# A change to a kernel

A Trainium2 kernel in raw Bass. Each change is traced through the code before it is run; then its result is given, and at the end why.

## The inputs

From the reference program:

~~~python
D_MODEL = 1024
BATCH = 1
SEQ = 256
DEPTH = 2
HEAD_DIM = 64
CHUNK = 64
FOX_HEADS = 4
FOX_BLOCK = 128
GLA_HEADS = 4
GLA_LOWRANK = 16
GLA_TAU = 16.0
RET_HEADS = 4
ROPE_THETA = 10000.0
SSD_HEADS = 8
SSD_GROUPS = 2
SSD_STATE = 64
SSD_CONV = 4
SSD_INNER = SSD_HEADS * HEAD_DIM
SSD_CONV_CH = SSD_INNER + 2 * SSD_GROUPS * SSD_STATE
FOX_W = FOX_HEADS * HEAD_DIM
GLA_W = GLA_HEADS * HEAD_DIM
RET_W = RET_HEADS * HEAD_DIM
N_BRANCH = 4
FFN_HIDDEN = ((8 * D_MODEL + 3 * 256 - 1) // (3 * 256)) * 256
NORM_EPS = 1e-6
IN_SPLITS = (FOX_W, FOX_W, FOX_W, FOX_HEADS,
             GLA_W, GLA_W, GLA_W, GLA_LOWRANK, GLA_W,
             RET_W, RET_W, RET_W, RET_W,
             SSD_INNER, SSD_CONV_CH, SSD_HEADS,
             N_BRANCH * D_MODEL)
N_IN = sum(IN_SPLITS)
N_BRANCHES = 4
BRANCH_WIDTH = D_MODEL // N_BRANCHES
MOBA_HEADS = 4
MOBA_HEAD_DIM = BRANCH_WIDTH // MOBA_HEADS
MOBA_BLOCK = 256
MOBA_TOPK = 3
Q_BLOCK = 128
CONV_WIDTH = 3
DIFF_HEADS = 4
def setup_inputs(seed=0):
    out = dict(first_inputs(seed))
    for name, value in second_inputs(seed + 1).items():
        if name != "x":
            out[name + "_2"] = value
    return out
def setup_inputs(seed=0):
    import zlib
    import numpy as np
    out = dict(_drawn_inputs(seed))
    spreads = {}
    factors = {'fox_qn': 3.825,
     'fox_kn': 5.695,
     'gla_norm': 2.858,
     'ret_norm': 2.851,
     'ssd_conv_b': 3.059,
     'diff_lambda_2': 2.89,
     'ssd_norm': 2.985,
     'diff_subln_g_2': 3.668,
     'pool_scale_2': 2.999,
     'ffn_norm_g_2': 2.861}
    for name, (base, spread) in spreads.items():
        noise = np.random.default_rng([zlib.crc32(name.encode()), seed]).standard_normal(out[name].shape)
        drawn = base * np.exp(spread * noise) if base else spread * noise
        out[name] = jnp.asarray(drawn.astype(out[name].dtype))
    for name, factor in factors.items():
        out[name] = (out[name] * factor).astype(out[name].dtype)
    return out
~~~

## The kernel

This version passes the check below. Parts that the changes do not touch are left out, as marked.

~~~python
import math
from contextlib import ExitStack
import numpy as np
import concourse.bass as bass
from concourse import mybir
F32 = mybir.dt.float32
F32R = mybir.dt.float32r
I32 = mybir.dt.int32
U32 = mybir.dt.uint32
U16 = mybir.dt.uint16
ALU = mybir.AluOpType
ACT = mybir.ActivationFunctionType
AX = mybir.AxisListType.X
P = 128
D = 1024
S = 256
KT = D // P
NT = S // P
L1 = 2
# ... lines 20 to 26 left out
FB = 256
# ... lines 28 to 56 left out
    at = 0
# ... lines 58 to 62 left out
    return np.eye(P, dtype=np.float32)
# ... lines 64 to 79 left out
def parameter_block(v):
# ... lines 81 to 89 left out
    half = lambda m: np.concatenate([twice(m), none(1)], 2)
# ... lines 91 to 100 left out
    at, out = 0, []
# ... lines 102 to 164 left out
G2 = {
    5: [(f"as{h}", [h]) for h in range(4)],
    8: [("pl", [0])], 9: [(("yT", 2), [2])], 10: [("dqk", [0, 1])], 11: [(("yT", 0), [2])], 12: [(f"ds{i}", [i]) for i in range(4)], 14: [("dt0", [0]), ("dt1", [1])], 15: [("do0", [2])], 16: [("dy0", [2])],
# ... lines 168 to 173 stand in the diff
def y_turn(k, i):
    return i + 1 if k[0] == "mix1" else 1 + sum(p < q for q in Y_AT if Y_AT[q] == i for p in Y_AT)
def pos_step(k, pos):
    return pos + (sum(p < pos for p in UP_AT) if k[0] == "mix2" else 0)
def up_step(br):
    return next(p for p in UP_AT if UP_AT[p] == br) + 1 + br
def program(nc, a, out, stop=99):
    ctx = ExitStack()
    with ctx:
# ... lines 183 to 188 left out
        def sb(name, shape, dtype=F32, at=None):
            size = int(np.prod(shape[1:])) * 4
            if at is None:
                at = top[0]
                top[0] += size + (-size) % 32
                assert top[0] <= base + room, (name, top[0] - base, room)
            return nc.alloc_sbuf_tensor_at(name, shape, dtype, offset=at)
# ... lines 196 to 204 left out
        g_at = top[0]
# ... lines 206 to 212 left out
        planes = sb("planes", [P, NT, 2 * FB], U16, at=u_at + 12288)
        planes_t = sb("planes_t", [P, NT, 4, P], U16, at=u_at + 14336)
# ... lines 215 to 224 left out
        mhi = sb("mhi", [P, KT, S], F32R, at=u_at + 4096)
        mlo = sb("mlo", [P, KT, S], F32R, at=u_at + 16384 + 4096)
        hrow = sb("hrow", [P, NT, D], at=g_at)
        rope_t = sb("rope_t", [P, 3, NT, 8, 32], at=g_at + 8192)
        sq = sb("sq", [P, NT, 512], at=g_at + 16384)
        fgain = sb("fgain", [P, D], at=g_at + 16384)
        NC = max(v[0] + v[1] for v in CST.values())
        cst = sb("cst", [P, NC])
        planes1 = sb("planes1", [P, NT, 2 * FB], U16, at=g_at + 10240)
        planes1_t = sb("planes1_t", [P, NT, 4, P], U16, at=g_at + 12288)
        kturn = sb("kturn", [P, 2, 2, S], at=g_at + 4096)
        eturn = sb("eturn", [P, 2, 2, P], at=g_at + 14336)
        def C(name, lo_=0, n=None):
            at, w = CST[name]
# ... lines 239 to 243 left out
        cols1, cols2, heads8, conv2, brow = (group(name, L1 * n).rearrange("p (l n) -> p l n", l=L1) for name, n in (
            ("cols1", 60), ("cols2", 25), ("heads8", 16), ("conv2", 6), ("brow", 12)))
        lam_in = group("lam_in", L1 * P).rearrange("p (l i n) -> p l i n", l=L1, i=4)
        posi = group("posi", NT).bitcast(I32)
        lam = sb("lam", [P, L1, 6])
# ... lines 249 to 253 left out
        wsm = sb("wsm", [P, L1, KT, 28])
# ... lines 255 to 349 left out
        bank = [ctx.enter_context(nc.psum_tensor(f"bank{i}", [P, 512], F32)) for i in range(8)]
# ... lines 351 to 358 left out
        free = [sem(f"bank_free{i}") for i in range(8)]
# ... lines 360 to 379 left out
        planes_out, planes_in = sem("planes_out"), [sem(f"planes_in{t}") for t in range(NT)]
        gturn_ready, glo_done = sem("gated_turned"), sem("gated_lo")
# ... lines 382 to 397 left out
        STEPS = dict(z_abs=1, z_log=1, decay=1, fox_ss=1, fox_rstd=1, fox_qn=1, z_hi=1, z_lo=1, rows_hi=1, kq_hi=8, kq_lo=5, y_turned=2, cb_lo=1, fox_exp=4, fox_p=4,
                     gla_prod=1, gla_p=4, gate_tanh=2, br_ss=3, br_rstd=3, y_gla=1, y_ret=1, rope=1, ret_decay=4,
# ... lines 400 to 406 stand in the diff
        uses, fulls = [0] * 8, [0] * 8
        USE, FULL, CH, FFB, HALF, TURN = {}, {}, {}, {}, {}, {}
        PLANE, SEND = {}, {}
        def plane(key, c):
            PLANE[key] = len(PLANE)
            SEND.setdefault(c, []).append(key)
        UPS = {}
        def gbank(n, t, k=None):
            return 2 * ((n + (k is not None and k[0] == "mix2")) % 2) + t
        def up_banks(k, n, br):
            if k[0] == "mix1":
# ... lines 418 to 421 left out
        def mbank(k, i):
            return (0, 1, X[0], X[1])[i] if k[0] == "mix1" else (X[2], X[3], X[0], X[1])[i]
# ... lines 424 to 445 left out
        for k in phases:
# ... lines 447 to 452 left out
            if k[0] in ("mix1", "mix2"):
                nb, groups, ny = (16, G1, 5) if k[0] == "mix1" else (13, G2, 4)
                for pos in range(2 * nb):
# ... lines 456 to 461 left out
                    if k[0] == "mix2" and pos in UP_AT:
# ... lines 463 to 466 left out
                if k[0] == "mix2":
                    for name, pos, n in TURNED2:
                        for i in range(n):
                            plane((k, name, i), c + pos_step(k, pos + i // NT + RAW - 1))
                if k[0] == "mix1":
                    for name, pos, n in TURNED1:
                        for i in range(n):
                            plane((k, name, i), c + pos + i // NT + RAW - 1)
                    for i in range(3, ny):
                        claim((k, "yT", i), X[i % 4])
                    for n in range(2):
                        for br in range(4):
                            claim((k, "up", n, br), *up_banks(k, n, br), streamed=True)
# ... lines 480 to 486 stand in the diff
                c += 2 * nb + ny + 4
                last_x = [(b, USE[(k, "out"), b] + 1) for b in range(4)]
# ... lines 489 to 532 left out
        def plane_no(k, j, t, it=0):
            return PLANE[k, "g", 0] + NT * j + t + 1 + 2 * NT * it
        def turned_no(k, name, i):
            return PLANE[k, name, i] + 1
        def yturn(i, j):
            return u[:, j, U1["gk" if i == 1 else "rk"]:U1["gk" if i == 1 else "rk"] + S]
        def plane_pair(key):
            n = PLANE[key] % NT
            a, b = {"mix1": (planes1, planes1_t), "mix2": (planes2, planes2_t)}.get(key[0][0], (planes, planes_t))
            return a[:, n], b[:, n]
        def use(key, b):
            return USE[key, b]
        def ev(key, b):
            return USE[key, b] + 1
        def fl(key, b):
            return FULL[key, b]
        def ybank(k, i):
            return X[i % 4] if k[0] == "mix1" else X[2] if i in (0, 2) else X[3]
        def yrow(k, kt, part):
            if k[0] == "mix2" and kt > 1:
# ... lines 553 to 589 left out
        def job_walk(eng, J, first, last, u0, tr, u1, dn, behind, late, after=lambda j: None):
# ... lines 591 to 628 left out
        def _(sp):
# ... lines 630 to 641 left out
            for c in range(END - 2):
# ... lines 643 to 646 left out
                else:
                    fetch(c, a["wdense"][c])
                    for key in SEND.get(c, ()):
                        rows, turned = plane_pair(key)
                        sp.wait_ge(planes_out, PLANE[key] + 1)
                        sp.dma_start_transpose(turned, rows).then_inc(planes_in[PLANE[key] % NT], 16)
# ... lines 653 to 679 left out
        def _(pe):
# ... lines 681 to 736 left out
            def transposes_to(key, b, srcs):
                pe.wait_ge(free[b], use(key, b))
                for i, src in enumerate(srcs):
                    last = tr(bank[b][:, i * P:(i + 1) * P], src)
                last.then_inc(full[b], 1)
# ... lines 742 to 927 left out
            def attend2(k, pos):
# ... lines 929 to 932 left out
                elif pos == 11:
                    pe.wait_ge(free[X[2]], use((k, "yT", 0), X[2]))
                    pe.wait_ge(gturn_ready, turned_no(k, "at", 5))
# ... lines 936 to 985 left out
            def mixer(k):
                c0, l = CH[k], k[1]
                first = k[0] == "mix1"
                nb, attend, ny = (16, attend1, 5) if first else (13, attend2, 4)
# ... lines 990 to 992 left out
                def branch_pair(br):
# ... lines 994 to 1000 left out
                    for n in range(2):
# ... lines 1002 to 1010 left out
                                mm(b, xl, hi[:, h, o:o + 512], start=False, stop=False)
                                last = mm(b, xh, lo[:, s, o:o + 512], start=False, stop=kk == 1)
# ... lines 1013 to 1020 stand in the diff
                        n, br, kt = branch_of(j)
                        banks, starts, ends = up_banks(k, n, br), j == 0 or branch_end(j - 1), branch_end(j)
# ... lines 1023 to 1045 left out
                for pos in range(2 * nb):
                    n, half = divmod(pos, 2)
# ... lines 1048 to 1069 left out
                if first:
                    ys = [U1["fq"], U1["gq"], U1["rq"], U1["xbc"], U1["xbc"] + 2 * P]
                    for i in range(3, ny):
# ... lines 1073 to 1076 left out
                c = c0 + 2 * nb + ny
                for b in range(4) if first else range(2):
                    pe.wait_ge(free[b], use((k, "out"), b))
                def other_columns():
# ... lines 1081 to 1087 stand in the diff
                              else other_columns if i == 0 and not first else lambda: None)
                    c += 1
            def feed_forward(k, J):
                c0 = CH[k]
                def up(j, it, c, half):
                    if j == 0:
                        for i in (2, 3) if half else (0,):
                            pe.wait_ge(free[X[i]], ev(("norm", k[1], k[0]), X[i]))
                    banks = [gbank(j, t) for t in range(NT)]
                    if half == 0:
                        for b in banks:
                            pe.wait_ge(free[b], use((k, "U", j), b) + it)
                    gemm_half(banks, c0 + c, 4 * half, half == 0, half == 1, it,
                              middle=(lambda: rest_of_norm(k)) if j == 0 and half == 0 else lambda: None)
# ... lines 1102 to 1136 left out
            def scatter(k, J, nj):
                last = nj - 1
                def turned():
# ... lines 1140 to 1142 left out
                    for t in range(NT):
                        done = tr(bank[b][:, t * P:t * P + P], pick_g[:, t, :])
                    done.then_inc(full[b], 1)
# ... lines 1146 to 1177 left out
            def expert_job(k, J, e, first, last):
                c0, per = CH[k] - 1, 3 * J
                def up(j, it, c, half):
# ... lines 1181 to 1183 left out
                    if j == 0:
                        pe.wait_ge(free[2 + half], ev((k, "gather"), 2 + half) + JU[2 + half] * e)
# ... lines 1186 to 1258 left out
        def _(act):
# ... lines 1260 to 1264 left out
            def go(dst, src, f, **kw):
                return nc.scalar.activation(dst, src, f, **kw)
            def conv(c, it=0, eo=0, per=0):
# ... lines 1268 to 1272 left out
                go(hi[:, c % HI, :], raw[:, c % RAW, :], ACT.Copy).then_inc(hi_ready, 1)
            def conv_first(i):
                act.wait_ge(first_in[i] if i < 3 else raw_full[0], 16)
                w = slice(512 * i, 512 * i + 512)
                go(hi[:, 0, w], raw[:, 0, w], ACT.Copy).then_inc(first_hi if i < 3 else hi_ready, 1)
            def round_narrow(l):
                if l == 0:
                    act.wait_ge(narrow_loaded, 16 * NNARROW)
                go(wsm_hi[:, :, :], wsm[:, l], ACT.Copy).then_inc(narrow_rounded, 1)
            def rsqrt(dst, src, n, eps, done):
                link(go(dst, src, ACT.Ln, scale=1.0 / n, bias=eps))
                go(dst, dst, ACT.Exp, scale=-0.5).then_inc(done, 1)
            def norm(k, n, ready):
# ... lines 1286 to 1305 left out
                if k[2] == "moe":
                    act.wait_ge(par2_loaded, 16 * NPAR2)
                    go(router_hi[:, :, :], router[:, :, :], ACT.Copy).then_inc(router_rounded, 1)
# ... lines 1309 to 1313 left out
                for i in range(4):
                    b = X[i]
                    act.wait_ge(full[b], fl(k, b))
                    for j in range(2):
                        kt = 2 * i + j
                        done = go(xhi[:, kt, :], bank[b][:, j * 256:j * 256 + 256], ACT.Copy, scale=gain_col(k, kt))
                    done.then_inc(norm_hi, 1)
# ... lines 1321 to 1325 left out
                if n == 0:
                    round_narrow(0)
                    conv(1)
                    for l in range(L1):
                        done = go(heads8[:, l, 0:8], heads8[:, l, 0:8], ACT.Exp)
                    done.then_inc(rates_ready, 1)
# ... lines 1332 to 1340 left out
            def softmax_exp(key, b, h, dst, done):
                act.wait_ge(free[b], ev(key, b))
                go(dst[:, 0:P], dst[:, 0:P], ACT.Exp, scale=-1.0, bias=small[:, 16 + 2 * h:17 + 2 * h], accum_out=small[:, 32 + h:33 + h])
                go(dst[:, P:3 * P], dst[:, P:3 * P], ACT.Exp, scale=-1.0, bias=small[:, 17 + 2 * h:18 + 2 * h],
                   accum_out=small[:, 36 + h:37 + h]).then_inc(done, 1)
# ... lines 1346 to 1359 left out
            def wait_full(key, b):
                act.wait_ge(full[b], fl(key, b))
# ... lines 1362 to 1369 left out
            def round_kq(k, key, i, b, scale):
                wait_full((k, key), b)
                go(kq[:, i].rearrange("p a b -> p (a b)"), bank[b][:, :], ACT.Copy, scale=scale).then_inc(T["kq_hi"], 1)
            def work1(k, pos):
# ... lines 1374 to 1376 left out
                if pos == 27:
                    act.wait_ge(gturn_ready, turned_no(k, "y2", 1))
# ... lines 1379 to 1386 left out
                if pos == 14:
                    act.wait_ge(gturn_ready, turned_no(k, "rt", 1))
                    go(kq[:, 0], kturn[:, 0], ACT.Copy).then_inc(T["kq_hi"], 1)
                    act.wait_ge(gturn_ready, turned_no(k, "rt", 3))
                    go(kq[:, 2], kturn[:, 1], ACT.Copy, scale=0.125).then_inc(T["kq_hi"], 1)
# ... lines 1392 to 1400 left out
                elif pos == 3:
# ... lines 1402 to 1404 left out
                    go(strips(0)[:, :, 1:3, :], z[:, :, 260:268].rearrange("p t (r j) -> p t r j", r=2), ACT.Copy).then_inc(T["z_hi"], 1)
                elif pos == 4:
# ... lines 1407 to 1409 left out
                    go(crow[:, 0], bank[X[3]][:, 0:S], ACT.Copy).then_inc(T["rows_hi"], 1)
# ... lines 1411 to 1425 left out
                elif pos == 11:
                    act.wait_ge(gturn_ready, turned_no(k, "gt", 1))
                    go(kq[:, 0], kturn[:, 0], ACT.Copy).then_inc(T["kq_hi"], 1)
                    act.wait_ge(gturn_ready, turned_no(k, "gt", 3))
                    go(eq[:, 0, :], eturn[:, :, :, :].rearrange("p e a b -> p (e a b)"), ACT.Copy).then_inc(T["kq_hi"], 1)
                    act.wait_ge(gturn_ready, turned_no(k, "gt", 5))
                    go(kq[:, 2], kturn[:, 1], ACT.Copy).then_inc(T["kq_hi"], 1)
# ... lines 1433 to 1447 left out
                elif pos == 20:
# ... lines 1449 to 1451 left out
                    go(kq[:, 0], E[:, 4:6, :], ACT.Copy).then_inc(T["kq_hi"], 1)
                elif pos == 23:
                    act.wait_ge(gturn_ready, turned_no(k, "xs", 3))
# ... lines 1455 to 1466 left out
            def work2(k, pos):
# ... lines 1468 to 1470 left out
                if pos == 4:
                    for i, name, scale in ((2, "aq", 0.125), (0, "ak", 1.0)):
                        act.wait_ge(gturn_ready, turned_no(k, name, 1))
                        go(kq2[:, i], aturn[:, i // 2], ACT.Copy, scale=scale).then_inc(T["kq2_hi"], 1)
                elif pos == 10:
                    key = (k, "dqk")
                    for i, scale in ((0, 1.0), (2, 32 ** -0.5)):
                        b = X[1 if i == 0 else 0]
                        wait_full(key, b)
                        go(kq2[:, i].rearrange("p a b -> p (a b)"), bank[b][:, :], ACT.Copy, scale=scale).then_inc(T["kq2_hi"], 1)
# ... lines 1481 to 1501 left out
            def round_y(k, i):
                l, b, first = k[1], ybank(k, i), k[0] == "mix1"
# ... lines 1504 to 1508 left out
                elif turned:
                    act.wait_ge(gturn_ready, turned_no(k, f"y{i}", 1))
                else:
                    wait_full((k, "yT", i), b)
                for j in range(2):
                    kt = 2 * i + j
                    src = ybT[:, j, :] if straight else yturn(i, j) if turned else bank[b][:, j * 256:j * 256 + 256]
# ... lines 1516 to 1526 stand in the diff
                nb, work, ny = (16, work1, 5) if first else (13, work2, 4)
                for pos in range(2 * nb):
# ... lines 1529 to 1543 left out
                c = c0 + 2 * nb
                if first:
                    for i in range(1, ny):
                        round_y(k, i)
                    for j in range(4 * ny):
                        if j % 4 == 0:
                            conv(c + j // 4 + 2)
# ... lines 1551 to 1560 stand in the diff
                    conv(c0 + c + 2, it)
                    for t in range(NT):
                        act.wait_ge(w_used, c0 + c + 1 + 6 * it)
                        go(silu[:, t, :], bank[gbank(j, t)][:, 0:FB], ACT.Silu, scale=nstat[:, 4 + t:5 + t]).then_inc(silu_done, 1)
                def turn(j, it):
                    for t in range(NT):
                        if j < J - 1:
                            act.wait_ge(gturn_ready, plane_no(k, j, t, it))
                            src = gturn[:, t]
                        else:
                            b = gbank(j, t)
                            act.wait_ge(full[b], fl((k, "T", j), b))
                            src = bank[b][:, 0:FB].rearrange("p (a b) -> p a b", a=2)
                        go(gated(j)[0][:, :, t, :], src, ACT.Copy).then_inc(ghi_done, 1)
                walk(act, J, lambda j, it, c: conv(c0 + c + 2, it) if c else None, turn, up_done, lambda j, it, c: conv(c0 + c + 2, it))
            def gathered(k, e):
                for i in range(2):
                    b = 2 + i
                    act.wait_ge(full[b], fl((k, "gather"), b) + JF[b] * e)
                    go(xhi[:, 4 * i:4 * i + 4, 0:P], bank[b][:, :].rearrange("p (m n) -> p m n", m=4), ACT.Copy).then_inc(gather_hi, 1)
            def rows_done(k, J, o, e, by_half=False, halves=(0, 1)):
                for n in halves:
# ... lines 1583 to 1586 left out
                    if by_half:
                        go(y_hi[:, n * 512:n * 512 + 512], bank[X[n]][:, :], ACT.Copy).then_inc(y_rounded, 1)
                    else:
                        go(y[:, n * 512:n * 512 + 512], bank[X[n]][:, :], ACT.Copy).then_inc(free[X[n]], 1)
            def expert_job(k, J, e, first, last):
# ... lines 1592 to 1595 left out
                def up_done(j, it, c):
# ... lines 1597 to 1600 left out
                    go(silu[:, 0, :], bank[j % 2][:, 0:FB], ACT.Silu).then_inc(silu_done, 1)
                def turn(j, it):
                    b = j % 2
                    act.wait_ge(full[b], fl((k, "T", j), b) + it + JF[b] * e)
                    go(ghi[:, :, j % 2, :], bank[b][:, 0:FB].rearrange("p (a b) -> p a b", a=2), ACT.Copy).then_inc(ghi_done, 1)
# ... lines 1606 to 1622 left out
            for k, ready in zip(phases, XREADY):
# ... lines 1624 to 1630 left out
                else:
                    def normalised(t):
                        act.wait_ge(rows_gained, t + 1)
                        go(hnorm[:, t, :], hrow[:, t, :], ACT.Copy, scale=nstat[:, 4 + t:5 + t]).then_inc(rows_normal, 1)
# ... lines 1635 to 1642 left out
                    for b, t, n in BY_ROWS:
                        act.wait_ge(free[b], ev((k, "scatter"), b) + JU[b] * (nj - 1))
                        half = slice(n * 512, n * 512 + 512)
# ... lines 1646 to 1653 left out
                    for t in range(NT):
                        act.wait_ge(gained, t + 1)
                        act.wait_ge(inverse_ready, t + 1)
                        go(hrow[:, t, 0:512], hrow[:, t, 0:512], ACT.Copy, scale=inverse2[:, t:t + 1]).then_inc(scaled, 1)
# ... lines 1658 to 1660 left out
        def _(dve):
# ... lines 1662 to 1667 left out
            def conv(c, it=0, eo=0, per=0):
# ... lines 1669 to 1671 left out
                V.tensor_tensor(lo[:, c % RAW, :], raw[:, c % RAW, :], hi[:, c % HI, :].bitcast(F32),
                                ALU.subtract).then_inc(lo_ready, 1)
            def conv_first(i):
# ... lines 1675 to 1679 left out
                V.tensor_tensor(lo[:, 0, w], raw[:, 0, w], hi[:, 0, w].bitcast(F32), ALU.subtract).then_inc(first_lo if i < 3 else lo_ready, 1)
# ... lines 1681 to 1701 left out
            def norm(k, n, before=None):
# ... lines 1703 to 1721 left out
                if f == "moe":
                    dve.wait_ge(router_rounded, 1)
                    V.tensor_tensor(router_lo[:, :, :], router[:, :, :], router_hi[:, :, :].bitcast(F32), ALU.subtract).then_inc(router_split, 1)
# ... lines 1725 to 1732 left out
                if n > 0 and f == "mix1":
                    dve.wait_ge(narrow_rounded, l + 1)
                    V.tensor_tensor(wsm_lo[:, l], wsm[:, l], wsm_hi[:, :, :].bitcast(F32), ALU.subtract).then_inc(narrow_split, 1)
# ... lines 1736 to 1743 left out
                if n == 0:
                    dve.wait_ge(narrow_rounded, l + 1)
                    V.tensor_tensor(wsm_lo[:, l], wsm[:, l], wsm_hi[:, :, :].bitcast(F32), ALU.subtract).then_inc(narrow_split, 1)
                    conv(1)
            def wait_full(key, b):
                dve.wait_ge(full[b], fl(key, b))
# ... lines 1750 to 1752 left out
            def normalised(hs, dst, exps, done, l):
# ... lines 1754 to 1757 left out
                for h in hs:
                    V.tensor_scalar(dst[:, h, 0:P], dst[:, h, 0:P], small[:, 40 + h:41 + h], None, ALU.mult)
                    V.tensor_scalar(dst[:, h, P:3 * P], dst[:, h, P:3 * P], small[:, 44 + h:45 + h], None, ALU.mult).then_inc(T[done], 1)
# ... lines 1761 to 1774 left out
            def sumsq(yv, scr, d, stat, done):
                link(V.tensor_tensor(scr, yv, yv, ALU.mult))
                V.tensor_reduce(stat, heads(scr, d), AX, ALU.add).then_inc(done, 1)
            def gated_norm(k, key, yo, go, which, done):
# ... lines 1779 to 1790 left out
                V.tensor_tensor(yv, yv, tg[:, :, :], ALU.mult).then_inc(T[done], 1)
# ... lines 1792 to 1815 left out
            def split_kq(k, key, n, i, b, scale=None):
# ... lines 1817 to 1819 left out
                if scale is None:
                    V.tensor_tensor(dst, src, h, ALU.subtract).then_inc(free[b], 1)
                else:
                    V.scalar_tensor_tensor(out=dst, in0=src, scalar=scale, in1=h, op0=ALU.mult, op1=ALU.subtract).then_inc(free[b], 1)
            def clamp_to(dst, b, key, done=None):
# ... lines 1825 to 1828 left out
                if done is not None:
                    r.then_inc(done, 1)
                return r
            def work1(k, pos):
# ... lines 1833 to 1866 left out
                elif pos == 3:
# ... lines 1868 to 1870 left out
                    V.tensor_tensor(strips(1)[:, :, 1:3, :], z[:, :, 260:268].rearrange("p t (r j) -> p t r j", r=2),
                                    strips(0)[:, :, 1:3, :].bitcast(F32), ALU.subtract).then_inc(T["z_lo"], 1)
                elif pos == 4:
# ... lines 1874 to 1876 left out
                    V.tensor_tensor(crow[:, 1], bank[X[3]][:, 0:S], crow[:, 0].bitcast(F32), ALU.subtract).then_inc(free[X[3]], 1)
# ... lines 1878 to 1895 left out
                elif pos == 11:
                    dve.wait_ge(T["kq_hi"], at("kq_hi", l, 3))
                    V.tensor_tensor(kq[:, 1], kturn[:, 0], kq[:, 0].bitcast(F32), ALU.subtract).then_inc(T["kq_lo"], 1)
                    dve.wait_ge(T["kq_hi"], at("kq_hi", l, 4))
                    V.tensor_tensor(eq[:, 1, :], eturn[:, :, :, :].rearrange("p e a b -> p (e a b)"), eq[:, 0, :].bitcast(F32),
                                    ALU.subtract).then_inc(T["kq_lo"], 1)
                    dve.wait_ge(T["kq_hi"], at("kq_hi", l, 5))
                    V.tensor_tensor(kq[:, 3], kturn[:, 1], kq[:, 2].bitcast(F32), ALU.subtract).then_inc(T["kq_lo"], 1)
# ... lines 1904 to 1906 left out
                elif pos in (14, 16, 19):
                    convolve(k, (14, 16, 19).index(pos))
                    if pos == 14:
                        dve.wait_ge(T["kq_hi"], at("kq_hi", l, 6))
                        V.tensor_tensor(kq[:, 1], kturn[:, 0], kq[:, 0].bitcast(F32), ALU.subtract).then_inc(T["kq_lo"], 1)
                        dve.wait_ge(T["kq_hi"], at("kq_hi", l, 7))
                        V.scalar_tensor_tensor(out=kq[:, 3], in0=kturn[:, 1], scalar=0.125, in1=kq[:, 2].bitcast(F32), op0=ALU.mult,
                                               op1=ALU.subtract).then_inc(T["kq_lo"], 1)
# ... lines 1915 to 1926 left out
                elif pos == 20:
# ... lines 1928 to 1930 left out
                    V.tensor_tensor(kq[:, 1], E[:, 4:6, :], kq[:, 0].bitcast(F32), ALU.subtract).then_inc(T["cb_lo"], 1)
                elif pos == 22:
# ... lines 1933 to 1936 left out
                    dve.wait_ge(gturn_ready, turned_no(k, "xs", 3))
# ... lines 1938 to 1969 left out
            def work2(k, pos):
                l = k[1]
                if pos == 4:
                    for n, i, scale in ((1, 2, 0.125), (2, 0, 1.0)):
                        dve.wait_ge(T["kq2_hi"], at("kq2_hi", l, n))
                        V.scalar_tensor_tensor(out=kq2[:, i + 1], in0=aturn[:, i // 2], scalar=scale, in1=kq2[:, i].bitcast(F32),
                                               op0=ALU.mult, op1=ALU.subtract).then_inc(T["kq2_lo"], 1)
                elif pos == 10:
                    for i, scale in ((0, 1.0), (2, 32 ** -0.5)):
                        b = X[1 if i == 0 else 0]
                        dve.wait_ge(T["kq2_hi"], at("kq2_hi", l, 3 + i // 2))
                        V.scalar_tensor_tensor(out=kq2[:, i + 1].rearrange("p a b -> p (a b)"), in0=bank[b][:, :], scalar=scale,
                                               in1=kq2[:, i].rearrange("p a b -> p (a b)").bitcast(F32), op0=ALU.mult,
                                               op1=ALU.subtract).then_inc(free[b], 1)
# ... lines 1984 to 1994 left out
                elif pos == 13:
                    cw = lambda tap, j: conv2[:, l, 2 * tap + j:2 * tap + j + 1]
                    dve.wait_ge(gturn_ready, turned_no(k, "cx", 1))
# ... lines 1998 to 2006 left out
                    dve.wait_ge(gturn_ready, turned_no(k, "cb", 1))
# ... lines 2008 to 2067 left out
            def mixer(k):
                c0, l = CH[k], k[1]
                first = k[0] == "mix1"
                nb, work, ny = (16, work1, 5) if first else (13, work2, 4)
                mixb = 8 if first else 5
                name, added = ("whole", "merged") if first else ("whole_b", "merged_b")
# ... lines 2074 to 2080 left out
                def last_sums(n):
                    dve.wait_ge(T[added], at(added, l, 4 * n + 4 if first else 2 * n + 6))
                    for t in range(NT):
                        b = up_banks(k, n, 3)[t]
                        dve.wait_ge(free[b], ev((k, "up", n, 3), b))
# ... lines 2086 to 2096 stand in the diff
                    if k == phases[1]:
                        if pos == 0:
                            halve_columns()
# ... lines 2100 to 2121 left out
                            shares(1, br)
                    if not first and pos == 25:
                        split_merged(0)
# ... lines 2125 to 2130 stand in the diff
                        split_y(k, i)
                    for j in range(4 * ny):
# ... lines 2133 to 2141 left out
                                split_merged(0)
                for i in range(4):
# ... lines 2144 to 2152 stand in the diff
                    if j < J - 1:
                        conv(c0 + c + 2, it)
                def up_done(j, it, c):
                    conv(c0 + c + 2, it)
                    for t in range(NT):
                        b = gbank(j, t)
                        dve.wait_ge(silu_done, f0 + 2 * j + t + 1 + 4 * it)
                        if j > 0:
                            dve.wait_ge(planes_out, plane_no(k, j - 1, t, it))
                        V.scalar_tensor_tensor(out=gprod[:, t, :], in0=bank[b][:, FB:2 * FB], scalar=nstat[:, 4 + t:5 + t],
                                               in1=silu[:, t, :], op0=ALU.mult, op1=ALU.mult).then_inc(free[b], 1)
                def turn(j, it):
                    for t in range(NT):
# ... lines 2166 to 2168 left out
                        if j < J - 1:
                            V.tensor_tensor(gl[:, :, t, :], gturn[:, t], gh[:, :, t, :].bitcast(F32), ALU.subtract).then_inc(glo_done, 1)
                        else:
                            V.tensor_tensor(gl[:, :, t, :], bank[b][:, 0:FB].rearrange("p (a b) -> p a b", a=2),
                                            gh[:, :, t, :].bitcast(F32), ALU.subtract).then_inc(free[b], 1)
# ... lines 2174 to 2186 left out
            def gathered(k, e, halves=(0, 1)):
                for i in halves:
                    b, rows = 2 + i, slice(4 * i, 4 * i + 4)
                    dve.wait_ge(gather_hi, 2 * e + i + 1)
                    V.tensor_tensor(xlo[:, rows, 0:P], bank[b][:, :].rearrange("p (m n) -> p m n", m=4),
                                    xhi[:, rows, 0:P].bitcast(F32), ALU.subtract).then_inc(free[b], 1)
            def scattered(k, e):
                dve.wait_ge(x_summed, 4 * NT)
                for n in range(2):
                    half = slice(n * 512, n * 512 + 512)
                    dve.wait_ge(y_rounded, n + 1)
                    V.tensor_tensor(y_lo[:, half], bank[X[n]][:, :], y_hi[:, half].bitcast(F32), ALU.subtract).then_inc(free[X[n]], 1)
# ... lines 2199 to 2201 left out
                for b, t, n in BY_ROWS:
                    half = slice(n * 512, n * 512 + 512)
# ... lines 2204 to 2215 left out
            def expert_job(k, J, e, first, last):
# ... lines 2217 to 2228 left out
                def up_done(j, it, c):
# ... lines 2230 to 2237 left out
                    V.tensor_tensor(gprod[:, 0, :], bank[j % 2][:, FB:2 * FB], silu[:, 0, :], ALU.mult).then_inc(free[j % 2], 1)
                    if last and j == J - 1:
                        V.tensor_tensor(*halves[1], ALU.subtract).then_inc(lo_ready, 1)
                def turn(j, it):
                    dve.wait_ge(ghi_done, f0 + j + 1 + 2 * it + J * e)
                    V.tensor_tensor(glo[:, :, j % 2, :], bank[j % 2][:, 0:FB].rearrange("p (a b) -> p a b", a=2),
                                    ghi[:, :, j % 2, :].bitcast(F32), ALU.subtract).then_inc(free[j % 2], 1)
# ... lines 2245 to 2402 left out
        def _(pool):
# ... lines 2404 to 2416 left out
            def split_halves(key, src):
                rows, _ = plane_pair(key)
                G.tensor_copy(rows.rearrange("p (h n) -> p h n", h=2), src.bitcast(U16).rearrange("p (n h) -> p h n", h=2)).then_inc(planes_out, 1)
            def join_halves(key, dst):
                _, turned = plane_pair(key)
                n = PLANE[key]
                pool.wait_ge(planes_in[n % NT], 16 * (n // NT + 1))
                G.tensor_copy(dst.bitcast(U16).rearrange("p m (n h) -> p m n h", h=2),
                              turned.rearrange("p (h m) n -> p m n h", h=2)).then_inc(gturn_ready, 1)
            def mix1(k):
# ... lines 2427 to 2444 left out
                pool.wait_ge(gturn_ready, turned_no(k, "gt", 5))
# ... lines 2446 to 2481 left out
                pool.wait_ge(gturn_ready, turned_no(k, "xs", 3))
# ... lines 2483 to 2493 left out
            def mix2(k):
                l = k[1]
                for i, (name, o) in enumerate((("aq", U2["qa"]), ("ak", U2["ka"]))):
# ... lines 2497 to 2499 left out
                    for t in range(NT):
                        join_halves((k, name, t), aturn[:, 1 - i, :, t * P:t * P + P])
                rows = P2m[:, :, :].rearrange("p h n -> p (h n)")
                for i in range(0, 6, 2):
                    for t in range(NT):
                        o = (i + t) * FB
                        pool.wait_ge(T["moba_p"], at("moba_p", l, (o + FB - 1) // 384 + 1))
                        split_halves((k, "at", i + t), rows[:, o:o + FB])
                    for t in range(NT):
                        o = (i + t) * FB
                        join_halves((k, "at", i + t), rows[:, o:o + FB].rearrange("p (m n) -> p m n", m=2))
                pool.wait_ge(T["conv_in"], at("conv_in", l))
                for i, (name, o) in enumerate((("cx", U2["cb"]), ("cb", U2["bb"]))):
                    for t in range(NT):
                        split_halves((k, name, t), u[:, t, o:o + 256])
                    for t in range(NT):
                        join_halves((k, name, t), cturn[:, i, :, t * P:t * P + P])
# ... lines 2517 to 2523 stand in the diff
                            pool.wait_ge(free[b0], ev((k, "up", n, 0), b0))
                        else:
                            pool.wait_ge(T[name], at(name, l, (4 if first else 2) * n + t + 1))
# ... lines 2527 to 2532 stand in the diff
                        b = gbank(j, t)
                        pool.wait_ge(free[b], ev((k, "U", j), b))
                        split_halves((k, "g", NT * j + t), gprod[:, t, :])
                    for t in range(NT):
                        if TURN[k] + j > 0:
                            pool.wait_ge(glo_done, turn_no(k, j, t) - NT)
                        join_halves((k, "g", NT * j + t), gturn[:, t])
# ... lines 2540 to 2640 left out
    arrays.update(cst=constants(), ident=identity(), onehot=bias_buckets(), poolw=pool_matrices(), ones8=np.ones((1, 8), np.float32))
    arrays.update(par=parameter_block(inputs), narrow=narrow_block(inputs))
    for name in _PACKED:
        del arrays[name]
    arrays.update(wdense=dense_stream(inputs), wexpert=expert_stream(inputs))
# ... lines 2646 to 2653 left out
~~~

## The check

Each version is built for the chip and then run in the instruction-level simulator with its race detector on. The run must end, and the outputs must be finite and agree with the reference within bounds. A version can fail by a data race, a semaphore race, a deadlock, NaN or inf, wrong values, a read of memory that it has not written, or a refusal by the build. The simulator fills memory that was never written with NaN and refuses most reads of bytes that still belong to an earlier tile.

## Change 1, to the kernel above

~~~diff
--- before.py
+++ after.py
@@ -168,6 +168,7 @@
     17: [(f"ds{i + 4}", [i]) for i in range(4)], 19: [("dt2", [0]), ("dt3", [1])], 20: [("do1", [2])], 21: [("dy1", [2])], 23: [(("yT", 3), [3])],
 }
 TURNED1 = (("gt", 8, 6), ("rt", 13, 4), ("xs", 17, 4), ("y1", 19, 2), ("y2", 23, 2))
+MERGED_TURNED = (1, 3)
 UP_AT = {14: 0, 18: 1, 22: 2, 24: 3}
 Y_AT = {9: 2, 11: 0, 15: 1, 23: 3}
 TURNED2 = (("aq", 2, 2), ("ak", 3, 2), ("at", 7, 6), ("cx", 10, 2), ("cb", 11, 2))
@@ -400,7 +401,7 @@
                      conv_out=3, conv_tanh=3, xbc=3, ssd_x=1, ssd_e=8, ssd_p=8, ssd_dx=2, z_tanh=1, y_ssd=1,
                      y_hi=5, merged=8, whole=4, m_hi=4,
                      moba_exp=4, moba_p=4, conv_in=1, dif_exp=8, dif_p=4, kq2_hi=4, kq2_lo=2, y_split=1, d_ss=1, d_rstd=1, y_dif=1, y_conv=1,
-                     y_hi_b=4, merged_b=8, whole_b=4, m_hi_b=4)
+                     y_hi_b=4, merged_b=8, whole_b=4, m_hi_b=4, m_lo=2, m_lo_b=2)
         T = {name: sem(name) for name in STEPS}
         def at(name, l, n=1):
             return l * STEPS[name] + n
@@ -480,7 +481,10 @@
                     for j in range(4 * ny):
                         if branch_end(j) and j % 4 != 3:
                             UPS[k, j] = len(UPS) + 1
-                for i in range(4):
+                for i in MERGED_TURNED:
+                    for t in range(NT):
+                        plane((k, f"m{i}", t), c + 2 * nb + ny + (3 if i == 1 or k == ("mix2", L1 - 1) else 5))
+                for i in (0, 2):
                     claim((k, "mT", i), mbank(k, i))
                 claim((k, "out"), 0, 1, 2, 3, streamed=True)
                 HALF[k, "out"] = len(HALF) + 1
@@ -1013,8 +1017,8 @@
                         last.then_inc(up_done if n == 0 else w_used, 1)
                 def merged_columns(half):
                     pe.wait_ge(T[name], at(name, l, 2 * half + 2))
-                    for i in (2 * half, 2 * half + 1):
-                        transposes_to((k, "mT", i), mbank(k, i), [u[:, t, (2 * i + j) * P:(2 * i + j + 1) * P] for j in range(2) for t in range(NT)])
+                    i = 2 * half
+                    transposes_to((k, "mT", i), mbank(k, i), [u[:, t, (2 * i + j) * P:(2 * i + j + 1) * P] for j in range(2) for t in range(NT)])
                 def branches():
                     c = c0 + 2 * nb
                     for j in range(4 * ny):
@@ -1081,7 +1085,11 @@
                     for b in (2, 3):
                         pe.wait_ge(free[b], use((k, "out"), b))
                 for i in range(4):
-                    pe.wait_ge(free[mbank(k, i)], ev((k, "mT", i), mbank(k, i)))
+                    if i in MERGED_TURNED:
+                        done = "m_lo" if first else "m_lo_b"
+                        pe.wait_ge(T[done], at(done, l, MERGED_TURNED.index(i) + 1))
+                    else:
+                        pe.wait_ge(free[mbank(k, i)], ev((k, "mT", i), mbank(k, i)))
                     gemm_rows((0, 1, 2, 3), c, lambda kk, t: (mhi[:, 2 * i + kk, t * P:t * P + P], mlo[:, 2 * i + kk, t * P:t * P + P]),
                               i == 0, i == 3, by_half=i == 3, by_columns=i == 0 and not first,
                               middle=(lambda: next_norm(k)) if i == 3 else (lambda: merged_columns(1)) if i == 1
@@ -1516,11 +1524,15 @@
                     last = go(yrow(k, kt, 0), src, ACT.Copy, scale=ycol[:, kt:kt + 1])
                 last.then_inc(T["y_hi" if first else "y_hi_b"], 1)
             def round_merged(k, half):
-                for i in (2 * half, 2 * half + 1):
-                    b = mbank(k, i)
-                    wait_full((k, "mT", i), b)
-                    go(mhi[:, 2 * i:2 * i + 2, :], bank[b][:, :].rearrange("p (j t) -> p j t", j=2), ACT.Copy,
-                       scale=0.5).then_inc(T["m_hi" if k[0] == "mix1" else "m_hi_b"], 1)
+                i = 2 * half
+                b = mbank(k, i)
+                wait_full((k, "mT", i), b)
+                go(mhi[:, 2 * i:2 * i + 2, :], bank[b][:, :].rearrange("p (j t) -> p j t", j=2), ACT.Copy,
+                   scale=0.5).then_inc(T["m_hi" if k[0] == "mix1" else "m_hi_b"], 1)
+            def round_turned(k, i):
+                act.wait_ge(gturn_ready, turned_no(k, f"m{i}", 1))
+                go(mhi[:, 2 * i:2 * i + 2, :], u[:, :, S * i:S * i + S], ACT.Copy,
+                   scale=0.5).then_inc(T["m_hi" if k[0] == "mix1" else "m_hi_b"], 1)
             def mixer(k):
                 c0, l = CH[k], k[1]
                 first = k[0] == "mix1"
@@ -1551,10 +1563,16 @@
                         if branch_end(j) and branch_of(j)[0:2] == (1, 2):
                             round_merged(k, 0)
                 c += ny
+                if not first:
+                    round_turned(k, 1)
                 for i in range(4):
                     conv(c + i + 2)
+                    if first and i == 0:
+                        round_turned(k, 1)
                     if i == 1:
                         round_merged(k, 1)
+                    if i == 2:
+                        round_turned(k, 3)
             def feed_forward(k, J):
                 c0 = CH[k]
                 def up_done(j, it, c):
@@ -2086,11 +2104,16 @@
                         m = u[:, t, n * 512:n * 512 + 512]
                         V.tensor_tensor(m, m, gates[:, t, 3072 + n * 512:3072 + n * 512 + 512], ALU.add).then_inc(T[name], 1)
                 def split_merged(half):
-                    for i in (2 * half, 2 * half + 1):
-                        b, done = mbank(k, i), "m_hi" if first else "m_hi_b"
-                        dve.wait_ge(T[done], at(done, l, i + 1))
-                        V.scalar_tensor_tensor(out=mlo[:, 2 * i:2 * i + 2, :], in0=bank[b][:, :].rearrange("p (j t) -> p j t", j=2), scalar=0.5,
-                                               in1=mhi[:, 2 * i:2 * i + 2, :].bitcast(F32), op0=ALU.mult, op1=ALU.subtract).then_inc(free[b], 1)
+                    i = 2 * half
+                    b, done = mbank(k, i), "m_hi" if first else "m_hi_b"
+                    dve.wait_ge(T[done], at(done, l, i + 1))
+                    V.scalar_tensor_tensor(out=mlo[:, 2 * i:2 * i + 2, :], in0=bank[b][:, :].rearrange("p (j t) -> p j t", j=2), scalar=0.5,
+                                           in1=mhi[:, 2 * i:2 * i + 2, :].bitcast(F32), op0=ALU.mult, op1=ALU.subtract).then_inc(free[b], 1)
+                def split_turned(i):
+                    done, lo_done = ("m_hi", "m_lo") if first else ("m_hi_b", "m_lo_b")
+                    dve.wait_ge(T[done], at(done, l, i + 1))
+                    V.scalar_tensor_tensor(out=mlo[:, 2 * i:2 * i + 2, :], in0=u[:, :, S * i:S * i + S], scalar=0.5,
+                                           in1=mhi[:, 2 * i:2 * i + 2, :].bitcast(F32), op0=ALU.mult, op1=ALU.subtract).then_inc(T[lo_done], 1)
                 for pos in range(2 * nb):
                     conv(c0 + pos_step(k, pos) + 2)
                     work(k, pos)
@@ -2125,6 +2148,7 @@
                         dve.wait_ge(w_used, c0 + up_step(3) + 1)
                         shares(1, 3)
                         last_sums(1)
+                        split_turned(1)
                 pos = 2 * nb
                 if first:
                     for i in range(1, ny):
@@ -2144,9 +2168,12 @@
                     if i < 3:
                         conv(c0 + pos + ny + i + 2)
                     if first and i == 0:
+                        split_turned(1)
                         last_sums(1)
                     if i == 1:
                         split_merged(1)
+                    if i == 2:
+                        split_turned(3)
             def feed_forward(k, J):
                 c0, f0 = CH[k], FFB[k]
                 def down(j, it, c):
@@ -2517,7 +2544,20 @@
             def merge(k):
                 l, first = k[1], k[0] == "mix1"
                 name = "merged" if first else "merged_b"
+                whole = "whole" if first else "whole_b"
+                def merged_halves(i):
+                    pool.wait_ge(T[whole], at(whole, l, 2 if i == 1 else 4))
+                    for t in range(NT):
+                        split_halves((k, f"m{i}", t), u[:, t, S * i:S * i + S])
+                def merged_joined(i):
+                    pool.wait_ge(planes_out, PLANE[k, f"m{i}", 1] + 1)
+                    for t in range(NT):
+                        join_halves((k, f"m{i}", t), u[:, :, S * i + t * P:S * i + t * P + P])
                 for n, br in ((0, 1), (0, 2), (1, 1), (1, 2)) if first else ((0, 1), (1, 1), (0, 2), (1, 2)):
+                    if first and (n, br) == (1, 1):
+                        merged_halves(1)
+                    if first and (n, br) == (1, 2):
+                        merged_joined(1)
                     for t in range(NT):
                         b0, b = up_banks(k, n, 0)[t], up_banks(k, n, br)[t]
                         if br == 1:
@@ -2527,6 +2567,11 @@
                         pool.wait_ge(free[b], ev((k, "up", n, br), b))
                         m = u[:, t, n * 512:n * 512 + 512]
                         G.tensor_tensor(m, m, gates[:, t, br * 1024 + n * 512:br * 1024 + n * 512 + 512], ALU.add).then_inc(T[name], 1)
+                if not first:
+                    merged_halves(1)
+                    merged_joined(1)
+                merged_halves(3)
+                merged_joined(3)
             def turn_blocks(k):
                 for j in range(FFJ[k[0]] - 1):
                     for t in range(NT):
~~~

### Trace

1. Hunks in order.
 - `MERGED_TURNED = (1, 3)`.
 - New semaphores `m_lo=2`, `m_lo_b=2`.
 - Plane keys `m1`, `m3` take send slots; `mT` claims remain for 0 and 2.
 - PE `merged_columns`: one transpose group per half. The PE row gemm waits on `m_lo` for i=1, 3.
 - ACT: `round_merged` is cut to i=2*half, and `round_turned` is added with its calls.
 - DVE: `split_merged` is cut likewise, and `split_turned` is added with its calls.
 - Pool `merge`: `merged_halves` and `merged_joined` use u columns 256..511 and 768..1023, the plane buffers, `planes_out`, `planes_in` and `gturn_ready`.

2. Shapes. For i=1, `split_halves` reads `u[:, t, 256:512]` (256 fp32) into a `[P, 512]` U16 plane. The join writes `u[:, :, 256+128t:384+128t]`, with m as the feature block and n as the token. Afterwards `u[:, j, 256:512]` is block j by 256 tokens, which matches `mhi[:, 2:4, :]`. Does join t=0 overwrite row tile 1 before its split has read it? `pool.wait_ge(planes_out, PLANE[k, f"m{i}", 1] + 1)` comes after both splits, and that wait also settles the Q7 ordering warning in the Trainium skill's GPSIMD page. In-place use closes.

3. Does PE still read those columns? `merged_columns(0)` reads u columns 0..255 and `merged_columns(1)` reads 512..767. The joins touch 256..511 and 768..1023, so they are disjoint. mhi starts at u_at+4096 bytes, column 1024, above both.

4. Semaphore counts. ACT order is `round_merged(0)`, `round_turned(1)`, `round_merged(1)` (i=2), `round_turned(3)`: `m_hi` 1, 2, 3, 4. DVE waits at i+1, giving 1, 2, 3, 4 in the same order. `m_lo` gains 1 for i=1 and 1 for i=3; PE waits `at(done, l, index+1)`, which is 1 and 2 in layer 0. These agree.

5. Plane numbering. Keys m1 t=0, 1 then m3 t=0, 1 follow the y planes, and the pool splits in that order. `planes_in[n % NT]` is waited at `16*(n//NT+1)`, one semaphore per parity. All transposes are issued by `sp`, so they form one stream. Nothing wrong shows here.

6. Which memory do the planes of mix1 occupy? `plane_pair` maps a key with `key[0][0] == "mix1"` to `planes1, planes1_t`. `planes1` is at `g_at + 10240`, size 2*512*2 = 2048 bytes, so 10240..12287. `planes1_t` is at `g_at + 12288`, so 12288..14335. What else lies there when `merge` runs?

7. The gates buffer is read as `gates[:, t, br * 1024 + n * 512 ...]`, four branches of 1024 columns per t. Its allocation line is left out; the region it would start at is `g_at`, with `hrow`, `rope_t`, `kturn` and `eturn` as overlays. With gates at `g_at`, byte 10240 is column 2560 of t=0. That is br=2, n=1: 2*1024+512 = 2560, ending 3071, exactly `planes1`. `planes1_t` is column 3072..3583, br=3, n=0.

8. Is that placement supported by printed lines? `mixb = 8 if first`, so projection block 13 is mix block 5, column 5*512 = 2560. Block 13's second half is pos 27, and ACT has `if pos == 27: act.wait_ge(gturn_ready, turned_no(k, "y2", 1))`. That holds ACT until the last old user of `planes1` has joined, just when block 13 arrives to overwrite those bytes. `TURNED1` ended with `y2` at pos 23. So the old program used `planes1` only before the gates filled it, and the overlay reading fits.

9. Now the pool trace in mix1, layer 0. The loop is (0,1), (0,2), (1,1), (1,2). Before (1,1), `merged_halves(1)` waits `whole` 2 and copies into `planes1[:, 0]` (gates t=0 columns 2560..2815) and `planes1[:, 1]` (2816..3071). The share of branch 2, half n=1, t=0 is consumed only at the later (1,2) trip: `G.tensor_tensor(m, m, gates[:, t, br * 1024 + n * 512 ...], ALU.add)`, columns 2560..3071. So live gates are overwritten by split halves of merged columns.

10. Is `planes1_t` harmful for m1? Its bytes are branch 3, n=0, t=0. `whole` 2 means `last_sums(0)` has added that share for both t. The transposed half is safe; the fault is in `planes1`.

11. How does it appear first? DVE `shares(1, 2)` must produce the gated product at columns 2560..3071 from the gate there, before `free[b]` with `ev((k, "up", 1, 2), b)` lets the pool add it. The bodies of `shares` and the positions of `last_sums(0)` are left out. Does any increment after the pool's plane write order it before the DVE work? The printed waits on the new pool work are in `round_turned` and `sp`; DVE reaches them through `split_turned(1)`, after the branch loop. Before that, its wait on the pool is `T[added]` in `last_sums`, and `last_sums(1)` also stands after the loop.

12. In the other direction, the pool's write follows only (0,2)'s bank wait and `whole` 2. If `last_sums(0)` stands before `shares(1, 2)`, the pool write and the transpose's read meet DVE's access with nothing between them. Half 0 is wanted early: ACT does `round_merged(k, 0)` at the end of branch (1, 2), needing PE transposes that follow `whole` 2, so an earlier `last_sums(0)` is likely. If it stood after, all would be ordered, but the live gates would still be overwritten before the pool reads them.

13. Remaining places. For m3, `merged_halves(3)` waits `whole` 4, when all gates of n=1 have been added, so `planes1` is dead. In mix2, all adds precede the new copies in pool order; `planes2`'s address is left out. Hang check: the m1 send slot is c0+2*nb+ny+3, a stream step beyond the branches; RAW is left out, and the first row gemm for i=0 does not need m1, so no cycle shows.

14. Forecast: the new pool copy into `planes1` before (1,1) destroys the live gates of branch 2, half 1. The detector should see it first as an unordered pool write against DVE's `shares(1, 2)`. A read of overwritten gates comes second, should the hidden order put `last_sums(0)` after it.

Verdict before the run: it fails with a data race (chance of passing: 7 in 100).

### Result

The version failed with a data race.

~~~text
RaceCondition: Single-core race (core 0)
READ(gates_56) without proper synchronization with prior op WRITE(planes1_82) which is Pool instruction #71, but this READ is only synchronized with Pool instructions through #70.
Prior Instruction I-15600 :  PL TensorCopy wait:S[whole]>=2 out=[dt.uint16@planes1_82_set:[[1024, 128], [1, 512]]] in=[dt.uint16@u_55_set+512:[[16384, 128], [1, 2], [2, 256]]]  update:S[planes_out]++1
Current Instruction I-13238 : DVE TensorScalarPtr wait:S[bank_free3]>=8 out=[dt.float32@gates_56_set+2560:[[8192, 128], [1, 512]]] in=[dt.float32@gates_56_set+2560:[[8192, 128], [1, 512]], 1, dt.float32@bank4_set:[[512, 128], [1, 512]]] op0=AluOpType.add reverse0=False op1=AluOpType.mult reverse1=False apply_transpose=False is_tensor_scalar_addr=False is_scalar_tensor_tensor=True is_tensor_tensor_scan=False negate_second_output=False  update:S[bank_free4]++1
~~~

## Trying a fix

Step 9 found it: Pool #71 (I-15600) writes planes1_82 after only whole>=2, while DVE I-13238 still reads gates_56 from 2560. Both m1 copies must follow the (1, 2) additions, confirmed complete by a merged count of 8; mix2 gets the same wait.

~~~diff
--- before.py
+++ after.py
@@ -2555,8 +2555,4 @@
                         join_halves((k, f"m{i}", t), u[:, :, S * i + t * P:S * i + t * P + P])
                 for n, br in ((0, 1), (0, 2), (1, 1), (1, 2)) if first else ((0, 1), (1, 1), (0, 2), (1, 2)):
-                    if first and (n, br) == (1, 1):
-                        merged_halves(1)
-                    if first and (n, br) == (1, 2):
-                        merged_joined(1)
                     for t in range(NT):
                         b0, b = up_banks(k, n, 0)[t], up_banks(k, n, br)[t]
@@ -2568,7 +2564,7 @@
                         m = u[:, t, n * 512:n * 512 + 512]
                         G.tensor_tensor(m, m, gates[:, t, br * 1024 + n * 512:br * 1024 + n * 512 + 512], ALU.add).then_inc(T[name], 1)
-                if not first:
-                    merged_halves(1)
-                    merged_joined(1)
+                pool.wait_ge(T[name], at(name, l, 8))
+                merged_halves(1)
+                merged_joined(1)
                 merged_halves(3)
                 merged_joined(3)
~~~

Each (1, 2) addition waits for DVE's product, so eight merged increments put every access to columns 2560 to 3071 before the copy. Plane order and totals stay unchanged. The m1 send slot lies past the branch chunks, and split_turned(1) needs nothing from last_sums(1), so no cycle appears. The risk is a second fault hidden behind the first: the address of planes2 and the later users of the gates region are left out. Chance of passing: 72 in 100.

The patched version passed the check.

The run confirms that with the copies after (1, 2) and the wait for eight, the check finds no race or deadlock; the patched version was not run on a chip. It cures the fault and gives up the overlap of m1's turning with mix1's (1, 1) additions. "Both m1 copies must follow the (1, 2) additions" is stricter than the overlap asks: `planes1` lies over columns 2560 to 3071 of `gates` at t=0 alone, so the copies need to follow only the (1, 2) addition of t=0. The move and the wait for eight were run together, so the run does not show which of them the check needed. In mix2 the copies already stood after all the additions in Pool's order, so there the wait is a guard that no run tested alone; `planes2`'s address is left out.

## Why change 1 failed

A scratch buffer laid over live data may be written only after the last access of that data on every engine. `merged` reaches 8 only after the additions of branches 1 and 2 for both halves, and each addition waits on `free[b]` for the DVE product that reads its bank and writes `gates`. `whole` at 2 says nothing of branch 2, half n=1.

The earlier plane users ended with `y2`, and `if pos == 27` waits for its second join; as far as the printed lines show, that protected the gates.

A chip is harmed: the overview of the Trainium skill says engines run in parallel and synchronize only by semaphores, so the split halves can replace the gate values, or the products that DVE has written over them.

The trace in hindsight. Steps 7 to 9 decided it, and they hold. Steps 7 and 8 inferred the left-out address of gates; the message confirms the overlap, though it prints no address. Steps 11 and 12 rested on left-out lines for `shares` and `last_sums(0)`; the message settles that no order exists between the pair. The ordered alternative was not run, and the patched version removes its cause too, since its copies follow the additions that use those columns.

To carry over. When a change adds a late user to a scratch buffer that overlays a larger buffer, convert both to the same unit and check that the part beneath is dead on every engine at the wait that admits the new write.
